# A change to a kernel

A Trainium2 kernel in raw Bass. Each change is traced through the code before it is run; then its result is given, and at the end why.

## The inputs

From the reference program:

~~~python
D_MODEL = 2048
BATCH = 1
SEQ = 256
DEPTH = 1
CONV_CH = 1024
CONV_K = 31
N_HEADS = 8
QK_NOPE = 128
QK_ROPE = 64
V_HEAD = 128
QK_HEAD = QK_NOPE + QK_ROPE
Q_LORA = 768
KV_LORA = 512
ATTN_CH = N_HEADS * V_HEAD
MIX_WIDTH = CONV_CH + ATTN_CH
IN_COLS = 2 * CONV_CH + Q_LORA + KV_LORA + QK_ROPE
ROPE_THETA = 10000.0
Q_BLOCK = 128
D_FF = ((8 * D_MODEL // 3 + 255) // 256) * 256
EPS = 1e-6
HEAD_DIM = 128
N_GDN_HEADS = 8
N_MOBA_HEADS = 8
GDN_WIDTH = N_GDN_HEADS * HEAD_DIM
MOBA_WIDTH = N_MOBA_HEADS * HEAD_DIM
MIX_WIDTH_2 = GDN_WIDTH + MOBA_WIDTH
IN_PROJ_WIDTH = 4 * GDN_WIDTH + 2 * N_GDN_HEADS + 3 * MOBA_WIDTH
GDN_CONV = 4
GDN_CHUNK = 64
MOBA_BLOCK = 256
MOBA_TOPK = 3
MOBA_Q_CHUNK = 64
REL_BUCKETS = 32
REL_MAX_DIST = 128
MEM_LEN = 256
N_XATTN_HEADS = 4
XATTN_WIDTH = N_XATTN_HEADS * HEAD_DIM
D_FF_2 = 5632
FFN_CONV = 3
NEG = -1e30
_drawn_inputs = setup_inputs
def setup_inputs(seed=0):
    out = dict(first_inputs(seed))
    for name, value in second_inputs(seed + 1).items():
        if name != "x":
            out[name + "_2"] = value
    return out
def setup_inputs(seed=0):
    import zlib
    import numpy as np
    out = dict(_drawn_inputs(seed))
    spreads = {}
    factors = {'conv_ln_b': 3.629,
     'mix_norm_g_2': 4.787,
     'gdn_norm_g_2': 8.0,
     'moba_norm_g_2': 23.018,
     'xattn_norm_g_2': 8.0,
     'mem_norm_g_2': 8.0,
     'ffn_norm_g_2': 6.32,
     'ffn_conv_b_2': 22.25,
     'final_norm_g_2': 8.026}
    for name, (base, spread) in spreads.items():
        noise = np.random.default_rng([zlib.crc32(name.encode()), seed]).standard_normal(out[name].shape)
        drawn = base * np.exp(spread * noise) if base else spread * noise
        out[name] = __import__('jax').numpy.asarray(drawn.astype(out[name].dtype))
    for name, factor in factors.items():
        out[name] = (out[name] * factor).astype(out[name].dtype)
    return out
~~~

## The kernel

This version passes the check below. Parts that the changes do not touch are left out, as marked.

~~~python
import math
from contextlib import ExitStack
import numpy as np
import concourse.bass as bass
from concourse import mybir
F32 = mybir.dt.float32
F32R = mybir.dt.float32r
I32 = mybir.dt.int32
ACT = mybir.ActivationFunctionType
ALU = mybir.AluOpType
AX = mybir.AxisListType
P = 128
T = 256
# ... lines 14 to 16 left out
EPS = 1e-6
H = 8
# ... lines 19 to 21 left out
CONV_K = 31
# ... lines 23 to 33 left out
KB = 1024
# ... lines 35 to 77 left out
    def __init__(self, name, turns, groups, x, scale=None, form="wide", column=None):
        self.name, self.turns, self.groups, self.x, self.scale = name, turns, groups, x, scale
# ... lines 80 to 83 left out
        self.sem, self.names, self.n = sem, names, 0
    def reach(self, ins, name):
        assert self.names[self.n] == name, (self.names[self.n], name)
        self.n += 1
        ins.then_inc(self.sem, 1)
    def wait(self, eng, name):
        eng.wait_ge(self.sem, self.names.index(name) + 1)
class Chain:
    def __init__(self, sem):
        self.sem, self.n = sem, 0
    def step(self, ins):
        self.n += 1
        ins.then_inc(self.sem, 1)
    def sync(self, eng):
        eng.wait_ge(self.sem, self.n)
    def link(self, eng, ins):
        self.step(ins)
        self.sync(eng)
def build(nc, A, out):
    with ExitStack() as ctx:
        def sem(name):
            return ctx.enter_context(nc.semaphore(name))
        base = (nc.sbuf_base + 31) // 32 * 32
        def sb(name, shape, dt=F32, at=None):
            return nc.alloc_sbuf_tensor_at(name, shape, dt, offset=at)
        top = [base]
        def room(nbytes):
            a = top[0]
            top[0] += (nbytes + 31) // 32 * 32
            assert top[0] <= nc.sbuf_usable_end, (top[0], nc.sbuf_usable_end)
            return a
# ... lines 115 to 122 left out
        a_ar = room(88 * KB)
        h2 = sb("h2", [P, FC, 2, T], F32R, a_ar)
        ar = sb("ar", [P, 88, T], F32, a_ar)
        cols = sb("cols", [P, NCOL], F32, room(4 * NCOL))
        ident = sb("ident_s", [P, P], F32, room(4 * P))
        ones = sb("ones", [P, P], F32, room(4 * P))
        a_half = room(4 * KB)
        half = sb("half", [P, 4, T], F32, a_half)
# ... lines 131 to 136 left out
        st_y = sb("st_y", [P, T], F32, room(KB))
        st_v = sb("st_v", [P, T], F32, room(KB))
        small = sb("small", [P, 2, 64], F32, room(512))
        rs_col = sb("rs_col", [P, 3, TT], F32, room(32))
        def col(name, k=0, n=1, rows=P):
            b, size = COLUMNS[name]
            return cols[0:rows, b + k:b + k + n]
        ps = ctx.enter_context(nc.psum_tensor("ps", [P, 8, W], F32))
# ... lines 145 to 153 left out
        ZA, ZZ, BA, ZB, VN2 = 0, 0, 32, 33, 49
        RQK, RBETA, RG = 85, 86, 87
# ... lines 156 to 169 left out
        masks = sb("masks_s", [P, 8, P], F32, a_ssq)
        nk = sb("nk", [P, 2, 2 * H], F32, room(128))
        rel_d = nc.dram_tensor("rel_d", [H, 384], F32, kind="Internal").ap()
        rel_s = nc.dram_tensor("rel_s", [H, P, 384], F32, kind="Internal").ap()
        def w_cols(w, at, width):
            v = w.rearrange("(c p) n -> p c n", p=P)
            return lambda i, k0, kn: [(slice(0, kn), slice(0, width), v[:, k0:k0 + kn, at:at + width])]
        def w_loop(w, at, step=W):
            v = w.rearrange("(c p) n -> p c n", p=P)
            return lambda i, k0, kn: [(slice(0, kn), slice(0, W), v[:, k0:k0 + kn, bass.ds(i * step + at, W)])]
        def w_heads(w, per, h0, n, off, width):
# ... lines 181 to 186 stand in the diff
        def group_of(g, j):
            for gr in g.groups:
                if gr["t"] <= j < gr["t"] + gr["tiles"]:
                    return gr, j - gr["t"]
        def gr_parts(g, j):
            return group_of(g, j)[0]["parts"]
        def slot(g, j):
            return (j + g.shift) % RAW
# ... lines 195 to 199 left out
        GEMMS = [
# ... lines 201 to 206 left out
            Gemm("uq", 1, [group(w_heads(A["w_uq"], 192, h0, n, off, width), 2, 3, out=(ar, Q1 + at, 0), parts=3)
                           for h0, n, off, width, at in ((0, 4, 0, 128, 0), (4, 4, 0, 128, 4), (0, 8, 128, 64, 8))],
                 lambda k: xq1[:, k], rs_x),
            Gemm("ukv", 1, [group(w_heads(A["w_ukv"], 256, h0, 4, 0, 128), 1, out=(ar, K1 + h0, 0), parts=4) for h0 in (4, 0)] +
                           [group(w_heads(A["w_ukv"], 256, h0, 4, 128, 128), 1, out=(ar, VN1 + h0 // 2, H // 2), kind="v", parts=4)
                            for h0 in (4, 0)],
                 lambda k: x2c(6 + k), rs_kv, column=0),
            Gemm("w_out", 2, [group(w_loop(A["w_out"], 0 + b * P, 2 * W), 4, out=(ar, M1 + b, 8), kind="sum")
                        for b in (0, 4)], x2c),
            Gemm("ffn", 11, [group(w_loop(A["w_gate"], 0), 4, kind="gate"),
                             group(w_loop(A["w_up"], 0), 4, kind="up")], x2c, rs_x),
# ... lines 218 to 224 stand in the diff
                             [group(w_cols(A["w_in_2"], 4112 + (4 + k) * W, W), 4, out=(ar, VN2 + 2 * k, H // 2), kind="v") for k in range(2)] +
                             [group(w_cols(A["w_in_2"], 3072 + k * W, W), 4, out=(ar, ZZ + 4 * k, 0)) for k in range(2)],
                 x2c, rs_x, form="narrow", column=1),
            Gemm("w_out_2", 2, [group(w_loop(A["w_out_2"], b * P, 2 * W), 4, out=(xt, 0 + b, 8), kind="add")
                        for b in (0, 4)], x2c),
            Gemm("xkv", 1, [group(w_cols(A["w_xkv_2"], 0, W), 4, out=(ar, XK, 0)),
                           group(w_cols(A["w_xkv_2"], W, W), 4, out=(ar, XVN, XH // 2), kind="v")], lambda k: xm2[:, k], rs_x, column=2),
            Gemm("xq", 1, [group(w_cols(A["w_xq_2"], 0, W), 4, out=(ar, XQ, 0))], x2c, rs_x),
            Gemm("xo", 1, [group(w_cols(A["w_xo_2"], 512 * n, W), 1, out=(xt, 4 * n, 0), kind="add")
# ... lines 234 to 257 left out
                g.per_unit += [len(gr["at"])] * (2 * gr["tiles"])
# ... lines 259 to 313 left out
        def load(sp, g):
            def body(i):
                for j in range(g.tiles):
                    gr, jj = group_of(g, j)
                    sp.wait_ge(products, used(g, i, 2 * j, 2 * slot_lag(g, i, j) - 1))
                    if g.name == "conv_in" and j == 0:
                        for k0, done in ((0, w_first), (HALF, w_loaded[slot(g, 0)])):
                            for ks, cs, src in gr["src"](i, k0, HALF):
                                sp.dma_start(w_raw[:, slot(g, 0), k0:k0 + HALF, cs], src).then_inc(done, 16)
# ... lines 323 to 347 left out
        def pair(gr, b):
            M = len(gr["at"])
# ... lines 350 to 361 left out
        def evict_act(act, g, i, gr):
            e = g.e0 + gr["e"] + i * g.ops
            M = len(gr["at"])
            if gr["form"] == "wide":
                if g.e0 + gr["e"] > 0:
                    act.wait_ge(evicted, e)
                for b in range(2):
                    c, n, h, banks = pair(gr, b)
                    group_ready(act, g, i, gr, b)
                    nc.scalar.activation(half[:, c:c + n, h], banks[:, :, h], ACT.Copy).then_inc(half_out, 1)
            f = g.f0 + i
            yield
            if g.name in STREAM_STAT:
                name = STREAM_STAT[g.name]
                r, before, parts = STATS[name]
# ... lines 377 to 381 left out
                where, base_c, step = gr["out"]
                y, sq = chunk(where, base_c, step, i, M), sq_buf[gr["n"] % 2]
                if isinstance(q, int) and q == parts - 1:
                    act.wait_ge(evicted, e + 1)
                    nc.scalar.activation(sq[:, 0:2, :], y[:, 0:2, :], ACT.Square).then_inc(sq_half, 1)
                    act.wait_ge(evicted, e + 2)
                    nc.scalar.activation(sq[:, 2:4, :], y[:, 2:4, :], ACT.Square).then_inc(squares, 1)
                else:
                    act.wait_ge(evicted, e + 2)
                    nc.scalar.activation(sq[:], y, ACT.Square).then_inc(squares, 1)
                if name in POST_GAIN:
                    act.wait_ge(squares, squares_before(name) + q + 1)
                    for m in range(M):
                        first = COLUMNS[POST_GAIN[name]][0] + 4 * gr["n"] + m
                        w = cols[:, first + 8 * i:first + 8 * i + 1] if isinstance(i, int) else cols[:, bass.ds(i * 8 + first, 1)]
                        nc.scalar.activation(y[:, m, :], y[:, m, :], ACT.Copy, scale=w).then_inc(geared, 1)
# ... lines 398 to 414 left out
        def evict_dve(dve, g, i, gr):
            e = g.e0 + gr["e"] + i * g.ops
            M = len(gr["at"])
            f = g.f0 + i
            kind = gr["kind"]
            if kind == "v":
                where, base_c, step = gr["out"]
# ... lines 422 to 428 left out
            if gr["form"] == "narrow":
                assert kind == "z"
                where, base_c, step = gr["out"]
                for b in range(2):
                    c, n, h, bank = pair(gr, b)
                    group_ready(dve, g, i, gr, b)
                    nc.vector.tensor_tensor(chunk(where, base_c + c, step, i, n)[:, :, h], bank[:, :, h],
                                            bc(g.scale, n)[:, :, h], ALU.mult).then_inc(evicted, 1)
                return
            h0 = g.h0 + gr["h"] + i * g.halves
            if kind == "add":
                _, base_c, step = gr["out"]
                for b in range(2):
# ... lines 442 to 444 left out
                    nc.vector.tensor_tensor(x, x, banks[:, :, T:2 * T], ALU.add).then_inc(add_half, 1)
                a0 = g.a0 + gr["e"] + i * g.ops
                for b in range(2):
# ... lines 448 to 450 left out
                    nc.vector.tensor_tensor(x, x, half[:, c:c + n, :], ALU.add).then_inc(evicted, 1)
# ... lines 452 to 461 left out
            else:
                where, base_c, step = gr["out"]
# ... lines 464 to 505 left out
            elif kind == "up":
# ... lines 507 to 514 left out
                for m in range(4):
                    nc.vector.tensor_tensor(chunk(h2[:, :, 1, :], m, 4, i), up[:, m, :],
                                            chunk(h2[:, :, 0, :], m, 4, i).bitcast(F32),
                                            ALU.subtract).then_inc(hid_lo, 1)
# ... lines 519 to 526 left out
        def fold_dve(dve, out, v, count):
            nc.vector.tensor_tensor(v[:, 0:2, :], v[:, 0:2, :], v[:, 2:4, :], ALU.add).then_inc(folded, 1)
            dve.wait_ge(folded, count)
            nc.vector.tensor_tensor(out, v[:, 0:1, :], v[:, 1:2, :], ALU.add).then_inc(summed, 1)
        def folds_before(name):
            return sum(p - (n in TAIL) - (n == "q") for n, p in earlier(name) if n != "mean")
        def chunk(where, first, step, i, n=None):
# ... lines 534 to 579 left out
        def multiply(pe, g, *stats, between=None, filler=None, at=FIRST + 1):
            def body(i, first=0, last=g.units):
                for u in range(first, last):
# ... lines 583 to 597 left out
                    if gr["form"] == "swap":
                        for t in range(TT):
                            bank = ps[:, gr["banks"] + t, :]
# ... lines 601 to 608 left out
                    for m, c0 in enumerate(gr["at"]):
# ... lines 610 to 612 left out
                        if gr["form"] == "wide":
                            bank = ps[:, gr["banks"] + m, :]
# ... lines 615 to 662 left out
        STATS = {}
        for name, parts in [("x", 4), ("q", 2), ("kv", 1), ("mean", 2), ("ln", 2), ("conv", 2), ("attn", 2),
                            ("mix", 4), ("ffn", 4), ("ff", 4), ("mix2", 4), ("mem", 4), ("xq", 4),
                            ("ffn2", 4), ("final", 4)]:
# ... lines 667 to 709 left out
        def prep_act(act, name, src, gain, ready=None, square=None, after=None, c0=0, count=None):
# ... lines 711 to 714 left out
            for c in range(c0, c0 + (count or n)):
# ... lines 716 to 719 left out
                else:
                    ins = nc.scalar.activation(x2[:, first + c, 0, :], src(c), ACT.Copy,
                                               scale=gain(c))
# ... lines 723 to 725 left out
        def prep_dve(dve, name, src, gain, square=None, c0=0, count=None):
            off, n, first = PREPS[name]
            x2 = PREP_TO.get(name, x2_)
            for c in range(c0, c0 + (count or n)):
                dve.wait_ge(x_hi, off + c + 1)
                hi = x2[:, first + c, 0, :].bitcast(F32)
                if gain is None:
                    ins = nc.vector.tensor_tensor(x2[:, first + c, 1, :], src(c), hi, ALU.subtract)
                else:
                    ins = nc.vector.scalar_tensor_tensor(x2[:, first + c, 1, :], src(c), gain(c), hi,
# ... lines 736 to 739 left out
        def prep_steps_act(act, name, src, gain, ready, after=None, first=None):
# ... lines 741 to 795 left out
        def sum_pe(pe, *names):
# ... lines 797 to 799 left out
            for name in names:
                _, before, parts = STATS[name]
                pe.wait_ge(summed, before + parts)
# ... lines 803 to 806 left out
        def sum_rows(pe, name):
            r, before, parts = STATS[name]
            pe.wait_ge(st_done, r)
            pe.wait_ge(summed, before + parts - 1)
            for k in range(parts - 1):
                nc.tensor.matmul(sum_out(name), ones[:], ssq[:, k, :], start=(k == 0), stop=False)
        def sum_quarter(pe, name, k):
            r, _, parts = STATS[name]
# ... lines 815 to 822 left out
            ins.then_inc(st_sum if k == parts - 1 else summed, 1)
        def sum_mixed(pe, name):
            r, before, parts = STATS[name]
            pe.wait_ge(st_done, r)
            pe.wait_ge(squares, squares_before(name) + parts)
            for c in range(4):
                nc.tensor.matmul(sum_out(name), ones[:], sq_buf[(parts - 1) % 2][:, c, :], start=(c == 0), stop=False)
            pe.wait_ge(summed, before + parts - 1)
# ... lines 831 to 837 left out
        def root_act(act, name, n):
            r = STATS[name][0]
            if name == "mean":
                act.wait_ge(st_sum, r + 1)
                nc.scalar.activation(st_y[:], sum_out(name), ACT.Copy, scale=1.0 / n).then_inc(st_root, 1)
# ... lines 843 to 847 left out
            nc.scalar.activation(y, y, ACT.Exp, scale=-0.5).then_inc(st_root, 1)
# ... lines 849 to 851 left out
        def refine_dve(dve, *names):
            for name in names:
                n, _ = norm(name)
                dve.wait_ge(st_sum, STATS[name][0] + 1)
                nc.vector.tensor_scalar(var_of(name)[0], sum_out(name), 1.0 / n, EPS, ALU.mult, ALU.add).then_inc(st_var, 1)
            for name in names:
# ... lines 858 to 860 left out
                newton(dve, v, y, norm(name)[1]).then_inc(st_done, 1)
                dve.wait_ge(st_done, r + 1)
        def newton(dve, v, y, dst):
            dve_chain.link(dve, nc.vector.scalar_tensor_tensor(v, v, -0.5, y, ALU.mult, ALU.mult))
            dve_chain.link(dve, nc.vector.tensor_tensor(v, v, y, ALU.mult))
            return nc.vector.scalar_tensor_tensor(dst, v, 1.5, y, ALU.add, ALU.mult)
        act_chain = Chain(sem("act_chain"))
        dve_chain = Chain(sem("dve_chain"))
# ... lines 869 to 882 left out
        ang, tmp_n, tmp_r, tmp_c = (ar[:, 73 + k, :] for k in range(4))
        PI = 3.1415925
        C1, C2 = 6.28125, 0.0019350051879882812
# ... lines 886 to 891 stand in the diff
            rope.wait(dve, "ang")
            rope.reach(nc.vector.tensor_scalar(tmp_n, ang, 1 / (2 * math.pi), 12582912.0, ALU.mult, ALU.add), "t")
            rope.wait(dve, "t")
            rope.reach(nc.vector.tensor_scalar(tmp_n, tmp_n, -12582912.0, None, ALU.add), "n")
            rope.wait(dve, "n")
            for k, c in enumerate((C1, C2, C3)):
                rope.reach(nc.vector.scalar_tensor_tensor(tmp_r, tmp_n, -c, ang if k == 0 else tmp_r,
                                                          ALU.mult, ALU.add), f"r{k + 1}")
                rope.wait(dve, f"r{k + 1}")
            rope.reach(nc.vector.tensor_scalar(tmp_c, tmp_r, math.pi / 2, None, ALU.add), "c1")
# ... lines 902 to 904 left out
            rope.reach(nc.vector.tensor_tensor(tmp_c, tmp_c, tmp_n, ALU.add), "c3")
            rope.wait(dve, "c3")
            dve_chain.link(dve, nc.vector.tensor_scalar(tmp_c, tmp_c, PI, -PI, ALU.min, ALU.max))
# ... lines 908 to 914 stand in the diff
            pe.wait_ge(evicted, G["w_out"].e0)
            for c in range(4):
                nc.tensor.matmul(ps[:, 4 + c, 0:T], rope_m[:, 0, :], ar[:, Q1 + 8 + c, :], start=True, stop=True)
# ... lines 918 to 933 left out
        def glu_act(act, k):
# ... lines 935 to 937 left out
            nc.scalar.activation(v, v, ACT.Sigmoid).then_inc(u_sig, 1)
            yield
        def conv_steps(dve):
            for k in range(2):
# ... lines 942 to 947 left out
                for s in range(CONV_K):
                    if s:
                        dve.wait_ge(tap1, 4 * k * CONV_K + len(mine) * s)
                    for c in mine:
                        y, u = ar[:, Z1 + c, :], ar[:, U1 + c, :]
                        w = col("conv_w", c * CONV_K + CONV_K - 1 - s)
                        if s == 0:
                            nc.vector.tensor_scalar(y, u, w, col("conv_b", c), ALU.mult, ALU.add).then_inc(tap1, 1)
                        else:
                            nc.vector.scalar_tensor_tensor(y[:, s:T], u[:, 0:T - s], w, y[:, s:T],
                                                           ALU.mult, ALU.add).then_inc(tap1, 1)
# ... lines 959 to 962 left out
        def diag_act(act):
            act.wait_ge(products, AHEAD_P + G["w_out"].p0)
            act.wait_ge(aux_loaded, 16 * N_AUX)
            for c in range(CV, CC):
                for s in range(CONV_K):
                    nc.scalar.activation(diag[:, (c - CV) * CONV_K + s, :], ident[:], ACT.Copy,
                                         scale=col("conv_w", c * CONV_K + CONV_K - 1 - s)).then_inc(diag_done, 1)
# ... lines 970 to 1001 left out
        def attn_scores(pe, a, h):
# ... lines 1003 to 1006 left out
            bank = ps[:, 4 + n % 2, :]
            for t, w, at in ((0, w0, 0), (1, w1, w0)):
                q = ar[:, a.q + h, t * P:(t + 1) * P]
                last = nc.tensor.matmul(bank[:, at:at + w], q, ar[:, a.k + h, 0:w], start=True, stop=not a.pe)
                if a.pe:
                    rows = slice(64 * (h % 2), 64 * (h % 2) + 64)
# ... lines 1013 to 1087 left out
        def attn_bias(dve, a, h):
# ... lines 1089 to 1094 left out
            bank = ps[:, 4 + n % 2, 0:w0 + w1]
            if a.bias:
                ins = nc.vector.scalar_tensor_tensor(s, bank, a.scale, a.bias(h), ALU.mult, ALU.add)
# ... lines 1098 to 1128 left out
        hn_sq, hn_rows, hn_root = sem("hn_sq"), sem("hn_rows"), sem("hn_root")
        hn_var = sem("hn_var")
        hn_done, hn_spread, hn_used = sem("hn_done"), sem("hn_spread"), sem("hn_used")
# ... lines 1132 to 1134 left out
        def headnorm_squares(act, src, sq, r):
            nc.scalar.activation(sq(r), span(src, 8 * r, 8), ACT.Square).then_inc(hn_sq, 1)
        def headnorm_root(act, name):
# ... lines 1138 to 1151 stand in the diff
                if h % 8 == 7:
                    yield
            p0 = SPREADS[name]
            pe.wait_ge(hn_done, k + 1)
            for hp in range(n // 2):
                if hp >= 4:
                    pe.wait_ge(hn_used, p0 + hp - 3)
                for hh in range(2):
                    last = spread(4 + hp % 4, hh, rows, 2 * hp + hh)
                last.then_inc(hn_spread, 1)
# ... lines 1162 to 1177 stand in the diff
                dve.wait_ge(hn_spread, p0 + hp + 1)
                v2 = span(src, 2 * hp, 2).rearrange("p c t -> p (c t)")
                if extra and hp < 4:
                    ins = nc.vector.scalar_tensor_tensor(v2, v2, extra, ps[:, 4 + hp % 4, :], ALU.mult, ALU.mult)
                else:
                    ins = nc.vector.tensor_tensor(v2, v2, ps[:, 4 + hp % 4, :], ALU.mult)
# ... lines 1184 to 1187 left out
        def rel_pool(pool):
            pool.wait_ge(products, AHEAD_P + G["qkv_a"].p0)
            column_pool(pool, 1, rs_x, "mix2")
            pool.dma_start(masks[:], A["masks"]).then_inc(mask_in, 16)
            pool.dma_start(rel_hot[:], A["hot"]).then_inc(rel_in, 16)
            pool.dma_start(rel_neg[:], A["hot_neg"]).then_inc(rel_in, 16)
            pool.dma_start(rel_b[:], A["rel_bias_2"]).then_inc(rel_in, 16)
# ... lines 1195 to 1197 left out
            pool.dma_start(rel_s, rel_d.unsqueeze(1).to_broadcast([H, P, 384])).then_inc(rel_out, 16)
# ... lines 1199 to 1209 left out
        def column_pool(pool, n, row, name):
            pool.wait_ge(st_done, STATS[name][0] + 1)
            pool.dma_start(rs_d[n:n + 1, :], row[0:1, :]).then_inc(col_out, 16)
# ... lines 1213 to 1218 left out
        def rel_dve(dve):
            dve.wait_ge(rel_ps, 1)
            nc.vector.tensor_tensor(rel_e[:], ps[0:H, 6, 0:384], rel_neg[:], ALU.add).then_inc(rel_sb, 1)
# ... lines 1222 to 1225 left out
        def gconv_taps(dve, b):
# ... lines 1227 to 1230 left out
            for s in range(GDN_K):
                if s:
                    dve.wait_ge(gc_tap, b * 15 + 4 * s)
                for m in range(4):
# ... lines 1235 to 1239 left out
                    else:
                        if s == GDN_K - 1 and m == 3:
                            dve.wait_ge(gc_tap, b * 15 + 15)
                        ins = nc.vector.scalar_tensor_tensor(y[:, s:T], u[:, 0:T - s], w, y[:, s:T],
# ... lines 1244 to 1288 left out
        def half_prob(base, t=ar):
            return t[:, base:base + 4, :].rearrange("p c t -> p (c t)").rearrange("p (n k) -> p n k", k=P)
        bb_ = [half_prob(BB0), half_prob(0, half)]
        wt_, s1_ = bb_
# ... lines 1293 to 1300 stand in the diff
        gl_nat = small[:, 0, 0:16]
        eg_nat = small[:, 1, 0:16]
        def part(v, s):
            return v[:, 8 * s:8 * s + 8, :]
        def pb(n0, n=4):
            return ps[:, n0:n0 + n, :].rearrange("p b t -> p (b t)").rearrange("p (n k) -> p n k", k=P)
        def mask(l, n):
            return masks[:, l:l + 1, :].to_broadcast([P, n, P])
        half_of = lambda s: range(8 * s, 8 * s + 8)
        levels = range(1, LV)
        gt = Milestones(sem("gdn_pe"), ["g_nat", "G_row", "nat", "kk0", "G_rows0", "G_rows1", "b_rows0", "kk1", "b_rows1",
# ... lines 1312 to 1314 left out
        gs = Milestones(sem("gdn_act"), ["beta", "ea", "e", "l", "x0", "x1", "qdec0", "dt0", "qdec1", "dt1", "vb0", "k0", "T00", "T01"] +
                        [f"{x}{l}{s}" for l in levels for x in ("W", "T") if (l, x) != (LV - 1, "T") for s in range(2)] +
                        ["u", "wT", "S1", "o"])
        gv = Milestones(sem("gdn_dve"), ["ya", "ny", "ab", "m", "sp", "g", "g_nat", "G_row", "nat", "gd", "dt0", "nk", "dt1",
                                         "at0a", "at0", "at1a", "at1", "qk0", "qk1", "vb1", "U00", "U01", "k1", "qd"] +
# ... lines 1320 to 1325 stand in the diff
            pool.wait_ge(mask_in, 16)
            for s in range(2):
                gv.wait(pool, f"at{s}")
# ... lines 1329 to 1335 left out
            for l in levels:
                if l < LV - 1:
                    for s in range(2):
                        gt.wait(pool, f"W{l}{s}")
                        level(l + 1, s)
        def mixer_dve(dve):
            tt, ts = nc.vector.tensor_tensor, nc.vector.tensor_scalar
# ... lines 1343 to 1353 left out
            next(taps)
            yield
            next(l2)
            next(taps)
            finish(taps)
            yield
            ba = ar[0:16, BA, :]
            gv.reach(ts(sp_v, ba, col("dt_bias", rows=16), None, ALU.add), "ya")
            gv.wait(dve, "ya")
            gv.reach(ts(sp_y, sp_v, -1.0, None, ALU.mult), "ny")
            gv.wait(dve, "ny")
            gv.reach(tt(sp_t, sp_v, sp_y, ALU.max), "ab")
            gv.reach(ts(sp_v, sp_v, 0.0, None, ALU.max), "m")
            next(l2)
            yield
            next(l2)
            yield
            gs.wait(dve, "l")
            gv.wait(dve, "m")
            gv.reach(tt(sp_v, sp_v, sp_t, ALU.add), "sp")
            gv.wait(dve, "sp")
            gv.reach(ts(sp_v, sp_v, small[0:16, 0, 0:1], -1.0, ALU.mult, ALU.mult), "g")
# ... lines 1376 to 1386 stand in the diff
            dve_chain.link(dve, nc.vector.tensor_copy(b_nat, ps[:, 7, 32:64].rearrange("p (c k) -> p c k", c=2)))
            gv.reach(nc.vector.tensor_copy(gl_nat, ps[:, 7, 64:80]), "nat")
            gv.wait(dve, "nat")
            gv.reach(tt(gl_nat, gl_nat, G_nat[:, 0, :], ALU.subtract), "gd")
            yield
            def decays(s):
                gt.wait(dve, f"G_rows{s}")
                for h in range(4 * s, 4 * s + 4):
                    for c in range(2):
                        ins = ts(dt_[:, 2 * h + c, :], pb(6, 2)[:, 2 * h + c - 8 * s, :],
# ... lines 1397 to 1403 left out
            gs.wait(dve, "x1")
# ... lines 1405 to 1410 left out
            def keys(s):
                gs.wait(dve, f"dt{s}")
                gt.wait(dve, f"kk{s}")
                gv.reach(tt(part(at_, s), pb(4, 2), part(dt_, s), ALU.mult), f"at{s}a")
                gt.wait(dve, f"b_rows{s}")
# ... lines 1416 to 1421 left out
            for s in range(2):
                gt.wait(dve, f"qk{s}")
                gv.reach(tt(part(qk_, s), pb(4 + 2 * s, 2), part(dt_, s), ALU.mult), f"qk{s}")
            yield
            gt.wait(dve, "vt1")
# ... lines 1427 to 1432 left out
            gt.wait(dve, "kt1")
            gv.reach(tt(part(kk_, 1), pb(6, 2), nk[:, 1, 8:16].unsqueeze(2).to_broadcast([P, 8, P]), ALU.mult), "k1")
            gs.wait(dve, "qdec1")
# ... lines 1436 to 1438 left out
            for l in levels:
                yield
                for s in range(2):
                    gt.wait(dve, f"UW{l}{s}")
# ... lines 1443 to 1448 left out
            gt.wait(dve, "wS")
# ... lines 1450 to 1476 left out
        def mixer_act(act):
            nc_a = nc.scalar.activation
            a = ATTN["moba"]
            copy = lambda out, src: nc_a(out, src, ACT.Copy)
            gconv_silu(act, 4)
# ... lines 1482 to 1488 stand in the diff
            yield
            gs.reach(nc_a(small[0:16, 0, 0:1], col("a_log", rows=16), ACT.Exp), "ea")
            gv.wait(act, "ab")
            gs.reach(nc_a(sp_t, sp_t, ACT.Exp, scale=-1.0), "e")
            gs.wait(act, "e")
            act.preload_act_table_set("natural_log")
            gs.reach(nc_a(sp_t, sp_t, ACT.Ln, bias=1.0), "l")
            yield from idle(4)
            gv.wait(act, "gd")
            gs.reach(nc_a(gl_nat, gl_nat, ACT.Exp), "x0")
            gs.reach(nc_a(eg_nat, G_nat[:, 1, :], ACT.Exp), "x1")
            yield
            def decayed(s):
                gt.wait(act, f"G_rows{s}")
# ... lines 1503 to 1524 left out
            gt.wait(act, "vt0")
# ... lines 1526 to 1528 left out
            gt.wait(act, "kt0")
# ... lines 1530 to 1532 left out
            for s in range(2):
                gt.wait(act, f"I_T{s}")
                gs.reach(copy(part(tt_, s), pb(4 + 2 * s, 2)), f"T0{s}")
            yield
            for l in levels:
                for s in range(2):
                    gt.wait(act, f"W{l}{s}")
# ... lines 1540 to 1542 left out
                if l < LV - 1:
                    for s in range(2):
                        gt.wait(act, f"TR{l}{s}")
                        gs.reach(copy(part(tt_, s), pb(4 + 2 * s, 2)), f"T{l}{s}")
                    yield
            gt.wait(act, "u")
            gs.reach(copy(u_, pb(4)), "u")
            yield
            gt.wait(act, "wT")
            gs.reach(copy(wt_, pb(4, 2)), "wT")
            gt.wait(act, "S1")
# ... lines 1554 to 1556 left out
            gt.wait(act, "o")
            gs.reach(copy(prob(OG), pb(4)), "o")
            yield
            gs.wait(act, "o")
# ... lines 1561 to 1584 left out
        def mixer_pe(pe, hn):
            mm, tr = nc.tensor.matmul, nc.tensor.transpose
# ... lines 1587 to 1597 left out
            for _ in range(4):
                next(l2)
                yield
            gv.wait(pe, "g")
            pe.wait_ge(hn_used, 8)
            for c in range(2):
                last = tr(ps[:, 7, 16 * c:16 * c + 16], sp_v[:, c * P:(c + 1) * P], ident[0:16, 0:16])
            gt.reach(last, "g_nat")
            yield
# ... lines 1607 to 1620 stand in the diff
                    last = mm(pb(bank, 2)[:, n - 8 * s, :], k_of(n // 2, n % 2), right(n // 2, n % 2), start=True, stop=True)
                gt.reach(last, f"{name}{s}")
            def rows_over(row, first, s, name):
                for h in range(4 * s, 4 * s + 4):
                    last = spread(6 + h // 2 - 2 * s, h % 2, row, first + h)
                gt.reach(last, f"{name}{s}")
# ... lines 1627 to 1646 stand in the diff
            gv.wait(pe, "at1")
            grams(6, 1, q_of, "qk")
            yield
            def flipped(s, of, name):
                for n in half_of(s):
                    last = tr(pb(4)[:, n, :], of(n // 2, n % 2), ident[:])
                gt.reach(last, f"{name}{s}")
# ... lines 1654 to 1657 left out
            gs.wait(pe, "vb0")
# ... lines 1659 to 1666 left out
            gs.wait(pe, "k0")
# ... lines 1668 to 1672 left out
            for l in levels:
                for s in range(2):
                    gp.wait(pe, f"B{l}{s}")
                    gs.wait(pe, f"T{l - 1}{s}")
# ... lines 1677 to 1680 left out
                for s in range(2):
                    gs.wait(pe, f"W{l}{s}")
# ... lines 1683 to 1696 left out
            gs.wait(pe, "u")
# ... lines 1698 to 1704 left out
            gs.wait(pe, "S1")
# ... lines 1706 to 1719 left out
            gs.wait(pe, "o")
# ... lines 1721 to 1755 left out
        def conv_norms_act(act):
# ... lines 1757 to 1765 left out
            for c in range(CC):
                nc.scalar.activation(ar[:, Z1 + c, :], ar[:, Z1 + c, :], ACT.Silu, bias=col("conv_ln_b", c),
                                     scale=col("conv_ln_g", c)).then_inc(ln_out, 1)
# ... lines 1769 to 1806 left out
        def apply(dve, src, n, first=0):
            v = span(src, first, n)
            nc.vector.tensor_tensor(v, v, bc(st_y, n), ALU.mult).then_inc(applied, 1)
            apply.n += 1
            dve.wait_ge(applied, apply.n)
        apply.n = 0
        ADDS = 6
# ... lines 1814 to 1820 stand in the diff
            sp.dma_start(cols[:, 0:DC], A["cols"][:, 0:DC]).then_inc(cols_first, 16)
            for g in GEMMS:
                load(sp, g)
        @block.gpsimd
        def _(pool):
# ... lines 1826 to 1832 stand in the diff
            pool.dma_start(pos_i[:], A["positions"].partition_broadcast(P).rearrange("a b t -> a (b t)")).then_inc(aux_loaded, 16)
            pool.dma_start(causal[:], A["causal"]).then_inc(aux_loaded, 16)
            pool.dma_start(rope_m[:], A["rope_m"]).then_inc(aux_loaded, 16)
# ... lines 1836 to 1838 left out
            gt.wait(pool, f"W{LV - 1}1")
            gp.wait(pool, f"B{LV - 1}1")
            rel_back_pool(pool)
            gt.wait(pool, "o")
            pool.wait_ge(biased, 2 * H)
            pool.dma_start(ar[:, MEM:MEM + DC, :], A["mem"]).then_inc(mem_in, 16)
# ... lines 1845 to 1866 left out
        def _(act):
# ... lines 1868 to 1873 left out
            for k, (c, last) in enumerate(XP):
                act.dma_start(xt[:, c:last, :], A["xt"][:, c:last, :]).then_inc(xt_loaded[k], 16)
# ... lines 1876 to 1946 left out
        def _(dve):
# ... lines 1948 to 1953 left out
            def add_norm(name, src, prep, pgain, g):
                refine(dve, name)
                g0 = 0 if name == "mix" else DC
                def add(c0, n):
# ... lines 1958 to 1960 left out
                    nc.vector.tensor_tensor(x, x, span(src, c0, n), ALU.add).then_inc(x_added, n)
                def low(c0, n):
# ... lines 1963 to 2078 left out
_IN = ["positions", "w_in", "w_uq", "w_ukv", "w_out", "w_gate", "w_up", "w_down", "w_in_2", "w_out_2",
       "w_xq_2", "w_xkv_2", "w_xo_2", "w_gate_2", "w_up_2", "w_down_2", "rel_bias_2"]
_DROP_LAYER = {n for n in _IN if n.startswith("w_")}
def _chunks(v):
    return np.ascontiguousarray(v.reshape(-1, P).T)
def layout(inputs):
    a = {n: np.asarray(inputs[n]) for n in inputs}
    arrays = {n: a[n][0] if n in _DROP_LAYER else a[n] for n in _IN}
    taps = lambda w: np.ascontiguousarray(w.reshape(w.shape[0], -1, P).transpose(2, 1, 0)).reshape(P, -1)
    heads = lambda v: np.concatenate([np.zeros(H, np.float32), v, np.zeros(P - 2 * H, np.float32)])[:, None]
    half = np.arange(P) % 32
    inv = (np.float32(10000.0) ** (-np.arange(0, 64, 2, dtype=np.float32) / np.float32(64))).astype(np.float32)
    vec = {"pre_mix": "pre_mix_norm", "q_norm": "q_norm", "kv_norm": "kv_norm", "conv_b": "conv_b",
           "conv_ln_g": "conv_ln_g", "conv_ln_b": "conv_ln_b", "conv_out": "conv_out_norm",
           "attn_out": "attn_out_norm", "post_mix": "post_mix_norm", "pre_ffn": "pre_ffn_norm",
           "post_ffn": "post_ffn_norm", "mix2": "mix_norm_g_2", "gdn_norm": "gdn_norm_g_2",
           "moba_norm": "moba_norm_g_2", "xattn": "xattn_norm_g_2", "mem": "mem_norm_g_2",
           "ffn2": "ffn_norm_g_2", "ffn_conv_b": "ffn_conv_b_2", "final": "final_norm_g_2"}
    parts = {k: _chunks(a[v]) for k, v in vec.items()}
    parts["conv_w"] = taps(a["conv_w"][0])
    parts["gdn_conv"] = taps(a["gdn_conv_w_2"][0])
    parts["ffn_conv"] = taps(a["ffn_conv_w_2"][0])
    parts["a_log"] = heads(a["gdn_a_log_2"][0])
# ... lines 2102 to 2122 left out
~~~

## The check

Each version is built for the chip and then run in the instruction-level simulator with its race detector on. The run must end, and the outputs must be finite and agree with the reference within bounds. A version can fail by a data race, a semaphore race, a deadlock, NaN or inf, wrong values, a read of memory that it has not written, or a refusal by the build. The simulator fills memory that was never written with NaN and refuses most reads of bytes that still belong to an earlier tile. The race detector takes semaphore waits and drains, with what follows from them, as order. Queue order serves between TensorE's matmuls and transposes, except in the row-tile case below; on another engine it does not order a compute instruction's write after an earlier compute instruction's read, whatever the distance. It also counts as data races, when nothing orders them, two engines on one PSUM bank and 32-partition quadrant, reads included; two matmuls from different row tiles of one tiling mode into one bank and quadrant; and two Pool instructions in which different Q7 cores both read or both write the same 16 partitions, the cores being counted from each operand's start partition. A wait on an engine's compute instruction covers its earlier compute instructions. Most reads of SBUF or PSUM bytes last written under another tensor's name are refused, padding included.

## Change 1, to the kernel above

~~~diff
--- before.py
+++ after.py
@@ -181,6 +181,10 @@
             v = w.rearrange("(c p) (h d) -> p c h d", p=P, d=per)
             return lambda i, k0, kn: [
                 (k, slice(0, n * width), v[:, k0 + k, h0:h0 + n, off:off + width]) for k in range(kn)]
+        def w_twice(w, at, width):
+            v = w.rearrange("(c p) n -> p c n", p=P)
+            return lambda i, k0, kn: [(slice(0, kn), slice(b, b + width), v[:, k0:k0 + kn, at:at + width])
+                                      for b in (0, width)]
         FULL = [0, 128, 256, 384]
         def group(src, tiles, kc=KC, at=FULL, out=None, kind="z", parts=1):
             return dict(src=src, tiles=tiles, kc=kc, at=at, out=out, kind=kind, parts=parts)
@@ -218,7 +222,7 @@
             Gemm("down", 2, [group(w_loop(A["w_down"], 0, 1024), 11, out=(tx, 16, 8), kind="sum"),
                              group(w_loop(A["w_down"], 512, 1024), 11, out=(tx, 20, 8), kind="sum")], h2c),
             Gemm("qkv_a", 1, [group(w_cols(A["w_in_2"], W * c, W), 4, out=(ar, ZA + 4 * c, 0)) for c in range(2)] +
-                             [group(w_cols(A["w_in_2"], 4096, 128), 4, at=[0], out=(ar, BA, 0))] +
+                             [group(w_twice(A["w_in_2"], 4096, 32), 4, at=[0], out=(ar, BA, 0), parts=2)] +
                              [group(w_cols(A["w_in_2"], W * c, W), 4, out=(ar, ZA + 4 * c, 0)) for c in range(2, 6)],
                  x2c, rs_x),
             Gemm("mix2b", 1, [group(w_cols(A["w_in_2"], 4112 + k * W, W), 4, out=(ar, ZB + 4 * k, 0)) for k in (0, 2, 1, 3)] +
@@ -886,6 +890,7 @@
         C3 = 2 * math.pi - C1 - C2
         def rope_tables_dve(dve):
             dve.wait_ge(aux_loaded, 16 * N_AUX)
+            dve_chain.step(nc.vector.tensor_tensor(sel[:], ident[0:48, 0:16], ident[0:48, 32:48], ALU.add))
             rope.reach(nc.vector.tensor_copy(tmp_r, pos_i[:]), "f")
             rope.wait(dve, "f")
             rope.reach(nc.vector.tensor_scalar(ang, tmp_r, col("inv_freq"), None, ALU.mult), "ang")
@@ -908,7 +913,7 @@
             rope.reach(nc.vector.tensor_scalar(tmp_r, tmp_r, PI, -PI, ALU.min, ALU.max), "s2")
         def rope_tables_act(act):
             rope.wait(act, "s2")
-            act.wait_ge(dve_chain.sem, 1)
+            act.wait_ge(dve_chain.sem, 2)
             rope_s.reach(nc.scalar.activation(ar[:, SIN, :], tmp_r, ACT.Sin), "sin")
             rope_s.reach(nc.scalar.activation(ar[:, COS, :], tmp_c, ACT.Sin), "cos")
         def rope_pe(pe):
@@ -1138,14 +1143,14 @@
             k = HN_AT[name]
             act.preload_act_table_set(LN_EXP)
             act.wait_ge(hn_var, k + 1)
-            act_chain.link(act, nc.scalar.activation(st_y[0:16, :], st_v[0:16, :], ACT.Ln))
-            nc.scalar.activation(st_y[0:16, :], st_y[0:16, :], ACT.Exp, scale=-0.5).then_inc(hn_root, 1)
+            act_chain.link(act, nc.scalar.activation(st_y[0:48, :], st_v[0:48, :], ACT.Ln))
+            nc.scalar.activation(st_y[0:48, :], st_y[0:48, :], ACT.Exp, scale=-0.5).then_inc(hn_root, 1)
         def headnorm_pe(pe, name, n, sq, rows):
             k, s0 = HN_AT[name], HN_SQ[name]
             for h in range(n):
                 if h % 8 == 0:
                     pe.wait_ge(hn_sq, s0 + h // 8 + 1)
-                last = nc.tensor.matmul(ps[0:16, 7, 0:T], zsel[:, 15 - h:31 - h], sq(h // 8)[:, h % 8, :],
+                last = nc.tensor.matmul(ps[0:48, 7, 0:T], zsel[:, 15 - h:63 - h], sq(h // 8)[:, h % 8, :],
                                         start=(h == 0), stop=(h == n - 1))
                 if h == n - 1:
                     last.then_inc(hn_rows, 1)
@@ -1162,16 +1167,21 @@
                 if hp % 2:
                     yield
         def spread(bank, hh, rows, h):
-            return nc.tensor.matmul(ps[:, bank, hh * T:(hh + 1) * T], ident[0:16, h:h + 1].to_broadcast([16, P]),
+            return nc.tensor.matmul(ps[:, bank, hh * T:(hh + 1) * T], sel[:, h:h + 1].to_broadcast([48, P]),
                                     rows, start=True, stop=True)
+        def two_parts(dve, rows, v, v_lo):
+            dve_chain.link(dve, nc.vector.tensor_copy(rows, v))
+            low = rows[32:48, :]
+            return nc.vector.tensor_tensor(low, v_lo, low.bitcast(F32), ALU.subtract)
         def headnorm_dve(dve, name, src, n, scale, rows, extra=None):
             k = HN_AT[name]
             dve.wait_ge(hn_rows, k + 1)
-            v, y = st_v[0:16, :], st_y[0:16, :]
-            nc.vector.tensor_scalar(v, ps[0:16, 7, 0:T], scale, EPS, ALU.mult, ALU.add).then_inc(hn_var, 1)
+            v, y = st_v[0:48, :], st_y[0:48, :]
+            nc.vector.tensor_scalar(v, ps[0:48, 7, 0:T], scale, EPS, ALU.mult, ALU.add).then_inc(hn_var, 1)
             yield
             dve.wait_ge(hn_root, k + 1)
-            newton(dve, v, y, rows).then_inc(hn_done, 1)
+            dve_chain.link(dve, newton(dve, v, y, y))
+            two_parts(dve, rows, y, st_y[32:48, :]).then_inc(hn_done, 1)
             yield
             p0 = SPREADS[name]
             for hp in range(n // 2):
@@ -1293,8 +1303,9 @@
         qdec_ = half_prob(TM)
         qd_ = ar[:, ZA:ZA + 8, P:T]
         sp_v, sp_y, sp_t = (half[0:16, k, :] for k in range(3))
-        row_b, row_g = ar[0:16, RBETA, :], ar[0:16, RG, :]
-        rows_hn = ar[0:16, RQK, :]
+        row_b, row_g = half[0:48, 3, :], half[0:48, 1, :]
+        rows_r = sb("rows_r", [48, 3, T], F32R, a_ar + RQK * KB)
+        rows_hn, rows_b, rows_g = (rows_r[:, k, :] for k in range(3))
         g_nat = small[:, :, 16:32]
         G_nat = small[:, :, 32:48]
         b_nat = small[:, :, 48:64]
@@ -1320,6 +1331,7 @@
                         [f"U{l}{s}" for l in levels for s in range(2)] + ["vnew"])
         gp = Milestones(sem("gdn_pool"), ["B00", "B01", "qk0", "qk1"] + [f"B{l}{s}" for l in levels for s in range(2)])
         z_act = sem("z_act")
+        parts_done = sem("parts_done")
         def gdn_pool(pool):
             def level(l, s):
                 gp.reach(nc.gpsimd.tensor_tensor(bb_[s], part(at_, s), mask(l, NP // 2), ALU.mult), f"B{l}{s}")
@@ -1376,11 +1388,15 @@
             next(l2)
             finish(l2)
             yield
+            gs.wait(dve, "beta")
+            two_parts(dve, rows_b, row_b, half[32:48, 3, :]).then_inc(parts_done, 1)
             gt.wait(dve, "g_nat")
             gv.reach(nc.vector.tensor_copy(g_nat, ps[:, 7, 0:32].rearrange("p (c k) -> p c k", c=2)), "g_nat")
             yield
             gt.wait(dve, "G_row")
-            gv.reach(nc.vector.tensor_copy(row_g, ps[0:16, 6, 0:T]), "G_row")
+            gv.reach(nc.vector.tensor_copy(row_g, ps[0:48, 6, 0:T]), "G_row")
+            gv.wait(dve, "G_row")
+            two_parts(dve, rows_g, row_g, half[32:48, 1, :]).then_inc(parts_done, 1)
             yield
             gt.wait(dve, "nat")
             dve_chain.link(dve, nc.vector.tensor_copy(G_nat, ps[:, 7, 0:32].rearrange("p (c k) -> p c k", c=2)))
@@ -1482,7 +1498,7 @@
             yield
             headnorm_root(act, "l2")
             yield
-            gs.reach(nc_a(row_b, ar[0:16, BA, :], ACT.Sigmoid), "beta")
+            gs.reach(nc_a(row_b, ar[0:48, BA, :], ACT.Sigmoid), "beta")
             yield
             yield
             gconv_silu(act, 5)
@@ -1607,14 +1623,15 @@
             gv.wait(pe, "g_nat")
             pe.wait_ge(mask_in, 16)
             for c in range(2):
-                last = mm(ps[0:16, 6, c * P:(c + 1) * P], g_nat[:, c, :], masks[:, 7, :], start=True, stop=True)
+                last = mm(ps[0:48, 6, c * P:(c + 1) * P], g_nat[:, c, :].unsqueeze(1).to_broadcast([P, 3, 16]), masks[:, 7, :],
+                          start=True, stop=True)
             gt.reach(last, "G_row")
             yield
             gv.wait(pe, "G_row")
             gs.wait(pe, "beta")
             for k, row in enumerate((row_g, row_b)):
                 for c in range(2):
-                    tr(ps[:, 7, 32 * k + 16 * c:32 * k + 16 * c + 16], row[:, c * P:(c + 1) * P], ident[0:16, 0:16])
+                    tr(ps[:, 7, 32 * k + 16 * c:32 * k + 16 * c + 16], row[0:16, c * P:(c + 1) * P], ident[0:16, 0:16])
             gt.reach(mm(ps[:, 7, 64:80], ones[:], g_nat[:, 0, :], start=True, stop=True), "nat")
             def grams(bank, s, right, name):
                 for n in half_of(s):
@@ -1627,20 +1644,21 @@
             grams(4, 0, k_of, "kk")
             yield
             gv.wait(pe, "nat")
-            rows_over(row_g, 8, 0, "G_rows")
+            pe.wait_ge(parts_done, 2)
+            rows_over(rows_g, 8, 0, "G_rows")
             yield
             gv.wait(pe, "dt0")
             gs.wait(pe, "qdec0")
-            rows_over(row_g, 8, 1, "G_rows")
+            rows_over(rows_g, 8, 1, "G_rows")
             yield
             gv.wait(pe, "dt1")
             gs.wait(pe, "qdec1")
-            rows_over(row_b, 0, 0, "b_rows")
+            rows_over(rows_b, 0, 0, "b_rows")
             yield
             gv.wait(pe, "at0a")
             grams(4, 1, k_of, "kk")
             gv.wait(pe, "at0")
-            rows_over(row_b, 0, 1, "b_rows")
+            rows_over(rows_b, 0, 1, "b_rows")
             yield
             gv.wait(pe, "at1a")
             grams(4, 0, q_of, "qk")
@@ -1814,7 +1832,8 @@
         block = ctx.enter_context(nc.Block())
         N_AUX = 4
         mem_in, out_done, start_v, start_p = sem("mem_in"), sem("out_done"), sem("start_v"), sem("start_p")
-        zsel = sb("zsel", [P, 32], F32, room(128))
+        zsel = sb("zsel", [P, 64], F32, room(256))
+        sel = sb("sel", [48, 16], F32R, room(64))
         applied, ln_out, x_added, out_ready = sem("applied"), sem("ln_out"), sem("x_added"), sem("out_ready")
         @block.sync
         def _(sp):
@@ -1826,7 +1845,7 @@
             pool.memset(ones[:], 1.0).then_inc(start_p, 1)
             pool.memset(zsel[:], 0.0).then_inc(start_p, 1)
             pool.wait_ge(start_p, 2)
-            pool.memset(zsel[:, 15:16], 1.0).then_inc(start_p, 1)
+            pool.memset(zsel[:, 15:48:32], 1.0).then_inc(start_p, 1)
             pool.wait_ge(xt_loaded[-1], 16)
             pool.dma_start(cols[:, DC:NCOL], A["cols"][:, DC:NCOL]).then_inc(cols_loaded, 16)
             pool.dma_start(ident[:], A["ident"]).then_inc(aux_loaded, 16)
~~~

### Trace

**Step 1. Hunks in order.**
- `w_twice`: two sources, slices (0,32) and (32,64), both reading the same 32 columns.
- `qkv_a`: the BA group uses `w_twice(…, 4096, 32)` with `parts=2`.
- `rope_tables_dve`: writes `sel` and adds one `dve_chain` step; the ACT wait goes 1 → 2.
- Headnorm root, PE and DVE: 16 rows become 48 in `st_y`, `st_v` and bank 7; `zsel` slices are 48 wide.
- `spread` uses `sel` with K=48; new `two_parts`.
- `row_b`, `row_g` move to `half` chunks 3 and 1; new `rows_r` lies over ar chunks 85 to 87.
- New semaphore `parts_done`; DVE splits both rows; `beta` reads 48 rows of BA.
- PE: G_row has 48 output rows; transposes use rows 0:16; `rows_over` reads `rows_g`, `rows_b`.
- `zsel` becomes [P,64], `sel` is [48,16] F32R, and the memset is at `15:48:32`.

**Step 2. BA weights.** For b=0 the slice is (0,32), for b=32 it is (32,64). The list has two entries and `parts=2`, the same pairing as `w_heads` with three k entries and `parts=3`. BA rows 0..15 and 32..47 then hold the same projections. With `at=[0]`, do stationary columns 64..127 hold anything unwritten? The ring slots were filled 512 wide by many earlier GEMMs under the same buffer, so those columns are old finite weights, and only rows 64..127 of BA take them. No printed line reads those rows. The slot conversion lines are left out.

**Step 3. `sel`.** `ident[0:48,0:16] + ident[0:48,32:48]` gives 1 at p=h and p=32+h, and 0 on rows 16..31. Both inputs start at partition 0. DVE has waited for `aux_loaded` 64, which covers four DMAs including `ident`. PE first reads `sel` after `hn_done`, a much later DVE increment, so the write is covered.

**Step 4. The chain count.** `step` adds 1 to n, and the link on the `tmp_c` clamp adds 1 more. ACT formerly waited for 1, and now waits for 2. ACT also waits for "s2", a later DVE instruction than the clamp, so it does not read `tmp_c` early. All increments come from DVE in order.

**Step 5. Headnorm sums.** The memset at 15:48:32 touches 15 and 47. For h=0 the slice 15:63 has ones at 0 and 32; for h=7, 8:56 gives 7 and 39; for h=15, 0:48 gives 15 and 47. All slices fit in 64. Rows 16..31 sum to 0, become EPS, and Ln then Exp(-0.5) gives about 1000, which is finite. That matters because 0 × NaN in `spread` would be NaN. The first matmul has start set and writes both quadrants.

**Step 6. Bank 7 and 6, quadrant 1.** Rows 32..47 add quadrant 1. Can another engine be there unordered? The printed neighbours (`tr` to `ps[:,7,…]`, `spread`) span all partitions and were already ordered against quadrant 0. DVE reads after `hn_rows` or `G_row`, as before. Nothing printed uses quadrant 1 alone.

**Step 7. `headnorm_dve`.** `newton` now writes `y` in place, linked. `two_parts` copies `y` to 48 rows, links, then writes rows 32..47 as `st_y[32:48]` minus the rounded value. Both inputs start at partition 32, so they share a quadrant. `hn_done` is on the last instruction and covers the copy. The next root's Ln overwrites `st_y` only after `hn_var` k+1, a later DVE instruction than the read. The second headnorm's copy to `rows_hn` comes after DVE waited for every `hn_spread` of the first. The calls that pass `rows` are left out; `rows_hn` keeps its name.

**Step 8. `spread` precision and operands.** Stationary `sel` and moving `rows` are both F32R, so types match. hi plus lo through two unit weights restores nearly the fp32 value. K=48 starts at partition 0, as K=16 did, so no new row position appears. Output is 256 columns, half a bank.

**Step 9. `row_b` in half[0:48,3].** ACT writes it at `beta`. Who read chunk 3 before? The wide evictions of `qkv_a` on DVE. `headnorm_root` before it waits for the l2 `hn_var`, which covers all earlier DVE work. Whether that lies after the last `qkv_a` eviction depends on call sites left out; `ya` writes half chunk 0 shortly after the first printed l2 step, which requires wide evictions to be finished by then. `mix2b` is `form="narrow"`, and `evict_act` writes `half` only for "wide". No printed write hits chunk 3 before its reads.

**Step 10. `row_g` in half[0:48,1].** This is `sp_y`'s chunk. `sp_y` is last read by "ab"; DVE then waits "m" and "sp", both later, before the G_row copy. Write after read is ordered. `sp_v`, `sp_t` are chunks 0 and 2 and do not overlap.

**Step 11. Is `half` overwritten too soon?** Pool writes `bb_[1]`, all of `half`, after `gv` at1. DVE reaches at1 after `b_rows1`, and PE's `b_rows1` follows the "nat" transposes. DVE's own reads in `two_parts` precede at1. The chain closes for both readers.

**Step 12. `rows_r`.** Offset 85 KiB plus 3 KiB ends exactly at 88 KiB. Writers and readers use the `rows_r` name; `row_b` and `row_g` stay under `half`. So no cross-name read appears. Rows 16..31 hold finite values: sigmoid outputs for b, and a third copy of G for g.

**Step 13. `parts_done`.** DVE increments to 1 after `rows_b`, to 2 after `rows_g`. PE waits for 2 before the first `rows_over`. `gs.wait(dve,"beta")` is already implied by the wait on "l". DVE's second split needs only G_row, which PE issues earlier, so no cycle forms.

**Step 14. G_row operand.** `g_nat[:,c,:].unsqueeze(1).to_broadcast([P,3,16])` is a stationary of 48 columns in three dimensions with a zero step. Output is 48 × 128. The hardware operand form takes step/count pairs; the Trainium skill does not say how the builder checks a 3-D stationary. Numerically it gives G on rows 0..15 and 32..47. Rows 8..15 are picked by `sel[:,8+h]`, betas by `sel[:,h]`.

**Step 15. Space.** `zsel` grows by 128 bytes and `sel` takes 64, so growth is 192 bytes. The total cannot be formed.

**Step 16. Weighing.** No traced access ends in a failure. The riskiest new access is ACT's write to `half` chunk 3 against wide evictions, closed by the `hn_var` wait and the narrow form, with part of the schedule unseen; next is the 3-D stationary at the build. The forecast is that the version should pass.

Verdict before the run: it passes the check (chance of passing: 77 in 100).

### Result

The version was refused by the build.

~~~text
AssertionError: matmul: the stationary operand (lhsT) lowers to [[128, 128], [0, 3], [1, 16]], which must be a [K, M] pattern with exactly one free dimension (got 3 dims including the partition dim); slice or rearrange lhsT so its free dims merge (the compiler back end: "RHS AP can only have one free dimension")
  line 2088, in _: multiply(pe, G["mix2b"], filler=mixer_pe(pe, hn))
  line 650, in multiply: body(0)
  line 588, in body: next(filler)
  line 1626, in mixer_pe: last = mm(ps[0:48, 6, c * P:(c + 1) * P], g_nat[:, c, :].unsqueeze(1).to_broadcast([P, 3, 16]), masks[:, 7, :],
~~~

## Trying a fix

The build refuses the stationary operand of the `G_row` matmul. `g_nat[:, c, :]` is 16 adjacent columns of `small`, whose row holds 2 x 64 = 128 elements. `.unsqueeze(1).to_broadcast([P, 3, 16])`, brought in by the change, turns it into `[[128, 128], [0, 3], [1, 16]]`: a step of 0 for three copies, then a step of 1. These two free dimensions cannot merge, while lhsT may have only one. Step 14 left this point open. A repair can supply 48 columns in one run. `g_nat` is `small[:, :, 16:32]`, and columns 32:64 are `G_nat` and `b_nat`, written only after "nat", which follows this matmul. DVE can place two further copies there, so `small[:, c, 16:64]` keeps all 48 output rows defined. The zero-step column in `spread` has one free dimension only.

~~~diff
--- before.py
+++ after.py
@@ -1392,4 +1392,6 @@
             two_parts(dve, rows_b, row_b, half[32:48, 3, :]).then_inc(parts_done, 1)
             gt.wait(dve, "g_nat")
+            for spare in (G_nat, b_nat):
+                nc.vector.tensor_copy(spare, ps[:, 7, 0:32].rearrange("p (c k) -> p c k", c=2))
             gv.reach(nc.vector.tensor_copy(g_nat, ps[:, 7, 0:32].rearrange("p (c k) -> p c k", c=2)), "g_nat")
             yield
@@ -1624,5 +1626,5 @@
             pe.wait_ge(mask_in, 16)
             for c in range(2):
-                last = mm(ps[0:48, 6, c * P:(c + 1) * P], g_nat[:, c, :].unsqueeze(1).to_broadcast([P, 3, 16]), masks[:, 7, :],
+                last = mm(ps[0:48, 6, c * P:(c + 1) * P], small[:, c, 16:64], masks[:, 7, :],
                           start=True, stop=True)
             gt.reach(last, "G_row")
~~~

The stationary now lowers to one free dimension of 48, and rows 0, 16 and 32 onward still receive the same G. The wait on "g_nat" covers the two earlier DVE copies. `G_nat` and `b_nat` are overwritten only after "nat", a later PE instruction than this matmul. No milestone or chain count changes, and no space is added. The main risk is a second fault hidden behind the build refusal, such as the F32R operands, the space total or left-out uses of the moved rows. Chance of passing: 77 in 100.

The patched version read memory that it had not written, or went out of bounds.

~~~text
RuntimeError: Attempt to read data for sbuf tensor w_raw_52 (id: 9) accessed memory that's potentially conflicting with
  - w_lo_53 (line 108, 
~~~

### A second try, on top of the first

The first fault is gone: the build went through, and a second fault that it hid now shows. The message, cut after "line 108,", says that a read of `w_raw` met bytes in conflict with `w_lo`. Before the change the BA group loaded 128 columns, `w_cols(A["w_in_2"], 4096, 128)`. `w_twice(..., 4096, 32)` writes columns 0:32 and 32:64 of the slot only, while `at=[0]` still stands for one stationary of 128 columns. Likely `w_lo` lies over `w_raw`, and the left-out conversion reads all 128 columns, so 64:128 still belong to an earlier tile's `w_lo`. Step 2 took those columns for old finite weights. The repair has to write all 128: the second source can run from column 32 to 128, with two parts as before.

~~~diff
--- before.py
+++ after.py
@@ -184,6 +184,6 @@
         def w_twice(w, at, width):
             v = w.rearrange("(c p) n -> p c n", p=P)
-            return lambda i, k0, kn: [(slice(0, kn), slice(b, b + width), v[:, k0:k0 + kn, at:at + width])
-                                      for b in (0, width)]
+            return lambda i, k0, kn: [(slice(0, kn), slice(b, b + n), v[:, k0:k0 + kn, at:at + n])
+                                      for b, n in ((0, width), (width, P - width))]
         FULL = [0, 128, 256, 384]
         def group(src, tiles, kc=KC, at=FULL, out=None, kind="z", parts=1):
~~~

The slot now receives 32 + 96 = 128 columns, the span that the passing kernel loaded. The second source reads columns 4096 to 4191, inside the range read before. BA rows 0..15 and 32..47 still get the same projections, and the count of DMAs stays two per load, so `parts=2` holds. What remains open is whether the reads behind this point, in the mixer and the head norms, hide a further fault; the traced order speaks against one. Chance of passing: 80 in 100.

The patched version passed the check.

The runs confirm that one run of 48 columns gets past the build and that filling all 128 columns lets the version pass; it was not run on a chip. The patch cures both faults for the check and takes back only the narrower load of the change, since the BA group again loads 128 columns; it also adds two DVE copies. That `w_lo` lies over `w_raw`, and that the conversion reads 128 columns, is a guess at left-out lines.

## Why change 1 failed

The message gives the rule for the first fault: a matmul's stationary operand must have exactly one free dimension. Two free dimensions of more than one element each merge only where the outer step equals the inner count times the inner step. The outer step would have to be 16 here, and it is 0. Before the change `g_nat[:, c, :]` was one run of 16, so nothing had to merge.

The second fault falls under the check's rule that most reads of bytes last written under another tensor's name are refused, padding included. Being finite does not help such bytes. What protected the BA group before was that its one source filled every column of its single 128-column stationary. The runs bear out that the narrower fill was the fault, since widening it alone turned the refusal into a pass; which left-out line made the read stays likely only.

On a chip. The build refuses this version, so no program exists and nothing reaches a chip.

The trace in hindsight. Step 14 reached the exact operand, called it "a stationary of 48 columns in three dimensions with a zero step", and left open whether the builder takes it. Step 16 ranked it behind the `half` chunk 3 write and forecast a pass. Noting that the operand form takes step/count pairs says nothing of what a matmul's weights may be, and the merge test was not done.

A comparison was also printed. `spread` broadcasts a single column, and `ones[:]` and `zsel[:, 15 - h:63 - h]` are single runs. The new operand was the only one of its kind among those printed, which called for a much lower chance.

Step 2 asked the right question about stationary columns 64..127 and answered it by value: old finite weights whose rows no printed line reads. The question that decides is under which name those bytes were last written, and the slot conversion was left out. The old source filled 128 columns and the new ones 64, which was reason enough for doubt.

Step 12's third copy of G is what the patched version builds, and it passed. The counts in steps 3, 5 and 15 hold.

To carry over. When a change broadcasts or reshapes a matmul's stationary operand, write out its [step, count] pairs and check that the free ones merge into one; a step of 0 over a run of several elements does not merge, and this builder refuses it. When a change loads fewer columns into a shared buffer, check that every column still read was last written under the name it is read by; that the old values are finite does not satisfy the check.
